# Weight ring split into separately placed high and low buffers with new padding, and the rotary table build moved later

A Trainium2 kernel in Tile, reviewed for correctness before it was run.

## The reference

~~~python
import math
import jax, jax.numpy as jnp
from jax import lax
import numpy as np
D_MODEL = 1024
BATCH = 1
SEQ = 512
DEPTH = 2
CONV_CH = D_MODEL // 2
CONV_GROUPS = 8
CONV_WIDTH = 31
MLA_HEADS = 8
QK_NOPE = 64
QK_ROPE = 32
V_HEAD = 64
Q_LORA = 384
KV_LORA = 256
ROPE_THETA = 10000.0
Q_BLOCK = 128
MIX_WIDTH = CONV_CH + MLA_HEADS * V_HEAD
IN_COLS = 2 * CONV_CH + Q_LORA + KV_LORA + QK_ROPE
POOL_WINDOWS = (2, 4, 8, 16)
POOL_GROUPS = len(POOL_WINDOWS)
POOL_GROUP = D_MODEL // POOL_GROUPS
D_FF = 2816
FFN_CONV = 3
EPS = 1e-6
N_EVEN = (DEPTH + 1) // 2
N_ODD = DEPTH // 2
kernel_name = "hybrid_conv_mla_pool_convffn"
def rmsnorm(x, g):
    xf = x.astype(jnp.float32)
    y = xf * lax.rsqrt(jnp.mean(xf * xf, axis=-1, keepdims=True) + EPS)
    return (y * g.astype(jnp.float32)).astype(x.dtype)
def layernorm(x, g, b):
    xf = x.astype(jnp.float32)
    mu = jnp.mean(xf, axis=-1, keepdims=True)
    var = jnp.mean(jnp.square(xf - mu), axis=-1, keepdims=True)
    y = (xf - mu) * lax.rsqrt(var + EPS)
    return (y * g.astype(jnp.float32) + b.astype(jnp.float32)).astype(x.dtype)
def causal_dwconv(x, w, b):
    K, C = w.shape
    y = lax.conv_general_dilated(
        x, w[:, None, :].astype(x.dtype), window_strides=(1,), padding=[(K - 1, 0)],
        dimension_numbers=("NWC", "WIO", "NWC"), feature_group_count=C)
    return y + b.astype(x.dtype)
def rope_tables(positions):
    inv_freq = 1.0 / (ROPE_THETA ** (jnp.arange(0, QK_ROPE, 2, dtype=jnp.float32) / QK_ROPE))
    ang = positions.astype(jnp.float32)[..., None] * inv_freq
    return jnp.cos(ang), jnp.sin(ang)
def apply_rope(x, cos, sin):
    xf = x.astype(jnp.float32)
    x1, x2 = jnp.split(xf, 2, axis=-1)
    return jnp.concatenate([x1 * cos - x2 * sin, x1 * sin + x2 * cos], axis=-1).astype(x.dtype)
def mla_attention(qn, qr, kn, kr, v):
    S = qn.shape[1]
    scale = 1.0 / math.sqrt(QK_NOPE + QK_ROPE)
    outs = []
    for i in range(S // Q_BLOCK):
        q0, k_end = i * Q_BLOCK, (i + 1) * Q_BLOCK
        s = (jnp.einsum("bqhd,bkhd->bhqk", qn[:, q0:k_end], kn[:, :k_end])
             + jnp.einsum("bqhr,bkr->bhqk", qr[:, q0:k_end], kr[:, :k_end]))
        s = s.astype(jnp.float32) * scale
        mask = (q0 + jnp.arange(Q_BLOCK))[:, None] >= jnp.arange(k_end)[None, :]
        s = jnp.where(mask, s, jnp.finfo(jnp.float32).min)
        p = jax.nn.softmax(s, axis=-1).astype(v.dtype)
        outs.append(jnp.einsum("bhqk,bkhd->bqhd", p, v[:, :k_end]))
    o = jnp.concatenate(outs, axis=1)
    return o.reshape(o.shape[0], S, MLA_HEADS * V_HEAD)
def conv_mla_mixer(h, cos, sin, w_in, conv_w, conv_b, conv_ln_g, conv_ln_b,
                   q_norm_g, w_uq, kv_norm_g, w_ukv, w_out):
    B, S, _ = h.shape
    proj = h @ w_in
    c0 = 2 * CONV_CH
    a, g = proj[..., :CONV_CH], proj[..., CONV_CH:c0]
    u = a * jax.nn.sigmoid(g)
    u = causal_dwconv(u, conv_w, conv_b)
    u = jax.nn.silu(layernorm(u, conv_ln_g, conv_ln_b))
    cq = proj[..., c0:c0 + Q_LORA]
    ckv = proj[..., c0 + Q_LORA:c0 + Q_LORA + KV_LORA]
    kr = proj[..., c0 + Q_LORA + KV_LORA:]
    q = (rmsnorm(cq, q_norm_g) @ w_uq).reshape(B, S, MLA_HEADS, QK_NOPE + QK_ROPE)
    qn, qr = q[..., :QK_NOPE], q[..., QK_NOPE:]
    qr = apply_rope(qr, cos[:, :, None, :], sin[:, :, None, :])
    kr = apply_rope(kr, cos, sin)
    kv = (rmsnorm(ckv, kv_norm_g) @ w_ukv).reshape(B, S, MLA_HEADS, QK_NOPE + V_HEAD)
    kn, v = kv[..., :QK_NOPE], kv[..., QK_NOPE:]
    o = mla_attention(qn, qr, kn, kr, v)
    return jnp.concatenate([u, o], axis=-1) @ w_out
def pool_mixer(h, pool_w, pool_scale):
    B, S, _ = h.shape
    hf = h.astype(jnp.float32).reshape(B, S, POOL_GROUPS, POOL_GROUP)
    t = jnp.arange(S)
    pooled = []
    for gi, w in enumerate(POOL_WINDOWS):
        xg = hf[:, :, gi]
        cs = jnp.cumsum(xg, axis=1)
        lag = jnp.pad(cs, ((0, 0), (w, 0), (0, 0)))[:, :S]
        cnt = jnp.minimum(t + 1, w).astype(jnp.float32)[None, :, None]
        pooled.append((cs - lag) / cnt - xg)
    p = jnp.stack(pooled, axis=2).astype(h.dtype)
    y = jnp.einsum("bsgc,gcd->bsgd", p, pool_w).reshape(B, S, D_MODEL)
    return y * pool_scale
def conv_ffn(h, w_up, ffn_conv_w, ffn_conv_b, w_down):
    uv = h @ w_up
    u, v = uv[..., :D_FF], uv[..., D_FF:]
    u = causal_dwconv(u, ffn_conv_w, ffn_conv_b)
    return (jax.nn.silu(u) * v) @ w_down
def setup_inputs(seed: int = 0) -> dict:
    key = jax.random.key(seed)
    ks = iter(jax.random.split(key, 40))
    f32 = jnp.float32
    def nrm(shape, fan_in):
        return jax.random.normal(next(ks), shape, f32) * (fan_in ** -0.5)
    def gain(shape):
        return 1.0 + 0.02 * jax.random.normal(next(ks), shape, f32)
    def bias(shape):
        return 0.02 * jax.random.normal(next(ks), shape, f32)
    x = jax.random.normal(next(ks), (BATCH, SEQ, D_MODEL), f32)
    offsets = jax.random.randint(next(ks), (BATCH, 1), 0, 1024, dtype=jnp.int32)
    positions = offsets + jnp.arange(SEQ, dtype=jnp.int32)[None, :]
    E, O, L = N_EVEN, N_ODD, DEPTH
    return {
        "x": x,
        "positions": positions,
        "norm_mix_e": gain((E, D_MODEL)),
        "w_in": nrm((E, D_MODEL, IN_COLS), D_MODEL),
        "conv_w": nrm((E, CONV_WIDTH, CONV_CH), CONV_WIDTH),
        "conv_b": bias((E, CONV_CH)),
        "conv_ln_g": gain((E, CONV_CH)),
        "conv_ln_b": bias((E, CONV_CH)),
        "q_norm_g": gain((E, Q_LORA)),
        "w_uq": nrm((E, Q_LORA, MLA_HEADS * (QK_NOPE + QK_ROPE)), Q_LORA),
        "kv_norm_g": gain((E, KV_LORA)),
        "w_ukv": nrm((E, KV_LORA, MLA_HEADS * (QK_NOPE + V_HEAD)), KV_LORA),
        "w_out": nrm((E, MIX_WIDTH, D_MODEL), MIX_WIDTH),
        "norm_mix_o": gain((O, D_MODEL)),
        "pool_w": nrm((O, POOL_GROUPS, POOL_GROUP, POOL_GROUP), POOL_GROUP),
        "pool_scale": gain((O, D_MODEL)),
        "norm_ffn": gain((L, D_MODEL)),
        "w_up": nrm((L, D_MODEL, 2 * D_FF), D_MODEL),
        "ffn_conv_w": nrm((L, FFN_CONV, D_FF), FFN_CONV),
        "ffn_conv_b": bias((L, D_FF)),
        "w_down": nrm((L, D_FF, D_MODEL), D_FF),
        "final_norm": gain((D_MODEL,)),
    }
def reference(x, positions, norm_mix_e, w_in, conv_w, conv_b, conv_ln_g, conv_ln_b,
              q_norm_g, w_uq, kv_norm_g, w_ukv, w_out, norm_mix_o, pool_w, pool_scale,
              norm_ffn, w_up, ffn_conv_w, ffn_conv_b, w_down, final_norm):
    cos, sin = rope_tables(positions)
    for l in range(DEPTH):
        if l % 2 == 0:
            e = l // 2
            h = rmsnorm(x, norm_mix_e[e])
            x = x + conv_mla_mixer(h, cos, sin, w_in[e], conv_w[e], conv_b[e],
                                   conv_ln_g[e], conv_ln_b[e], q_norm_g[e], w_uq[e],
                                   kv_norm_g[e], w_ukv[e], w_out[e])
        else:
            o = l // 2
            h = rmsnorm(x, norm_mix_o[o])
            x = x + pool_mixer(h, pool_w[o], pool_scale[o])
        h = rmsnorm(x, norm_ffn[l])
        x = x + conv_ffn(h, w_up[l], ffn_conv_w[l], ffn_conv_b[l], w_down[l])
    return rmsnorm(x, final_norm)
_drawn_inputs = setup_inputs
def setup_inputs(seed=0):
    import zlib
    import numpy as np
    out = dict(_drawn_inputs(seed))
    spreads = {}
    factors = {'norm_mix_e': 5.066,
     'conv_b': 15.982,
     'conv_ln_g': 71.815,
     'conv_ln_b': 81.901,
     'q_norm_g': 8.0,
     'kv_norm_g': 8.0,
     'norm_mix_o': 36.251,
     'pool_scale': 41.488,
     'norm_ffn': 13.082,
     'ffn_conv_b': 19.75,
     'final_norm': 20.335}
    for name, (base, spread) in spreads.items():
        noise = np.random.default_rng([zlib.crc32(name.encode()), seed]).standard_normal(out[name].shape)
        drawn = base * np.exp(spread * noise) if base else spread * noise
        out[name] = __import__('jax').numpy.asarray(drawn.astype(out[name].dtype))
    for name, factor in factors.items():
        out[name] = (out[name] * factor).astype(out[name].dtype)
    return out
~~~

## The kernel before

This version passed the check below.

~~~python
import math
from contextlib import ExitStack
import concourse.bass as bass
import concourse.tile as tile
from concourse import mybir
from concourse._compat import with_exitstack
F32 = mybir.dt.float32
F32R = mybir.dt.float32r
I32 = mybir.dt.int32
AF = mybir.ActivationFunctionType
ALU = mybir.AluOpType
AX = mybir.AxisListType
P = 128
S = 512
DM = 1024
KD = DM // P
DFF = 2816
NF = DFF // P
HEADS = 8
CW = 31
EPS = 1e-6
SCALE = 1.0 / math.sqrt(96.0)
NEG = -3.0e36
WINDOWS = (2, 4, 8, 16)
BIG = 1.5 * 2.0**23
HUGE = 1.5 * 2.0**34
TURN_LIMIT = 0.4999999
RSQRT_MAGIC = float(0x5F3759DF)
C_NE, C_CB, C_LG, C_LB, C_QG, C_KG, C_NO, C_PS, C_NF, C_FN = 0, 8, 12, 16, 20, 23, 25, 33, 41, 57
C_CW = 65
C_FW = C_CW + CW * 4
C_FB = C_FW + 2 * 3 * NF
N_COL = C_FB + 2 * NF
WARM = 40
PE_TAPS = 16
W_PAD, T_PAD, R_PAD = 48, 80, 184
GLU, LAT, BLK, END = 3, 4, 2, 0
@with_exitstack
def kernel_body(
    ctx: ExitStack,
    tc: tile.TileContext,
    xT: bass.AP,
    pos: bass.AP,
    cols: bass.AP,
    w_in0: bass.AP,
    w_in1: bass.AP,
    w_uq: bass.AP,
    w_ukv: bass.AP,
    w_out: bass.AP,
    pool_w: bass.AP,
    w_up: bass.AP,
    w_down: bass.AP,
    turns: bass.AP,
    squares: bass.AP,
    mask: bass.AP,
    bands: bass.AP,
    out: bass.AP,
):
    nc = tc.nc
    act, dve, pool, pe = nc.scalar, nc.vector, nc.gpsimd, nc.tensor
    p_c = ctx.enter_context(tc.tile_pool(name="consts", bufs=1))
    p_x = ctx.enter_context(tc.tile_pool(name="resid", bufs=KD))
    p_w = ctx.enter_context(tc.tile_pool(name="weights", bufs=3))
    p_t = ctx.enter_context(tc.tile_pool(name="temps", bufs=8))
    p_s = ctx.enter_context(tc.tile_pool(name="small", bufs=16))
    p_d = ctx.enter_context(tc.tile_pool(name="bounce", bufs=1, space=bass.MemoryType.DRAM))
    p_ps = ctx.enter_context(tc.tile_pool(name="psum", bufs=6, space=bass.MemoryType.PSUM))
    count = [0]
    def uid(s):
        count[0] += 1
        return f"{s}{count[0]}"
    def bank():
        return p_ps.tile([P, S], F32, tag="ps", name=uid("ps"))
    def aux(tag="aux"):
        return p_ps.tile([P, S], F32, tag=tag, bufs=1, name=uid(tag))
    def temp():
        return p_t.tile([P, 2 + S], F32, tag="t", name=uid("t"))[:, :S]
    def small(n=4, dt=F32):
        return p_s.tile([P, 8], dt, tag=f"s{dt}", name=uid("s"))[:, :n]
    def split(dst, src):
        i = act.copy(dst[0], src)
        dve.tensor_tensor(dst[1], src, dst[0].bitcast(F32), op=ALU.subtract)
        return i
    def split_scaled(dst, src, scale):
        act.activation(dst[0], src, AF.Copy, scale=scale)
        dve.scalar_tensor_tensor(
            dst[1], src, scale, dst[0].bitcast(F32), op0=ALU.mult, op1=ALU.subtract
        )
    def mm3(ps, a, b, start, stop):
        pe.matmul(ps, a[0], b[0], start=start, stop=False)
        pe.matmul(ps, a[0], b[1], start=False, stop=False)
        pe.matmul(ps, a[1], b[0], start=False, stop=stop)
    def pair(t, lo=0, hi=S):
        if isinstance(t, tuple):
            return t[0][:, lo:hi], t[1][:, lo:hi]
        return t[:, 0, lo:hi], t[:, 1, lo:hi]
    def halves(pl, tag, n, bufs):
        hl = [[pl.tile([P, S], F32R, tag=tag + i, bufs=bufs, name=uid(tag + i)) for _ in range(n)]
              for i in "hl"]
        return list(zip(*hl))
    def part(w, i, n=P):
        return w[0][:, i * n : (i + 1) * n], w[1][:, i * n : (i + 1) * n]
    def rows_of(t, a, b):
        return t[a:b, 0, :], t[a:b, 1, :]
    stream = (
        [(w_in0[k], 512) for k in range(KD)]
        + [(w_in1[m], 1024) for m in (4, 5, 6, 7, 8, 9, 0, 1, 2, 3)]
        + [(w_uq[0], 768), (w_ukv[0], 1024), (w_ukv[1], 1024)]
        + [(w_uq[i], 768) for i in (1, 2, 3)]
        + [(w_out[i], 1024) for i in (0, 1, 2, 4, 5, 6, 3, 7)]
    )
    for l in range(2):
        if l:
            stream += [(pool_w[i], 1024) for i in range(2)]
        stream += [(w_up[2 * NF * l + i], 1024) for i in range(2 * NF)]
        stream += [(w_down[NF * l + i], 1024) for i in range(NF)]
    raws, ready = [], []
    p_w.tile([P, W_PAD], F32, tag="pad", bufs=1, name="w_pad")
    given = [0]
    def fetch():
        src, n = stream[len(raws)]
        raw = p_w.tile([P, 1024], F32, tag="raw", name=uid("raw"))[:, :n]
        nc.sync.dma_start(raw, src)
        raws.append(raw)
    def prepare():
        i = len(ready)
        if i == len(raws):
            fetch()
        n = stream[i][1]
        hi = p_w.tile([P, 1024], F32R, tag="hi", name=uid("hi"))[:, :n]
        lo = p_w.tile([P, 1024], F32R, tag="lo", name=uid("lo"))[:, :n]
        copied = split((hi, lo), raws[i])
        raws[i] = None
        ready.append((hi, lo))
        return copied
    def weights(ahead=1):
        given[0] += 1
        while len(ready) < min(given[0] + ahead, len(stream)):
            prepare()
        w = ready[given[0] - 1]
        ready[given[0] - 1] = None
        return w
    idle = p_c.tile([P, P], mybir.dt.bfloat16, name="idle")
    dve.memset(idle, 0.0)
    p_t.tile([P, T_PAD], F32, tag="pad", bufs=1, name="t_pad")
    misc = p_s.tile([P, 24], F32, tag="misc", bufs=1, name="misc")
    spare, floor, q_scale = misc[:, 0:1], misc[:, 4:8], misc[:, 8:12]
    mv = misc[:, 12:20].rearrange("p (a b) -> p a b", b=2)
    dve.memset(spare, 1.0)
    act.activation(spare, spare, AF.Copy)
    ps = bank()
    for _ in range(WARM):
        pe.matmul(ps[:, :P], idle, idle, start=True, stop=True)
    col = p_c.tile([P, N_COL], F32, name="col")
    nc.sync.dma_start(col[:, :C_CW], cols[:, :C_CW])
    def c(i):
        return col[:, i : i + 1]
    sq = p_c.tile([P, 3, P], F32, name="sq")
    ident, ones, fold_kr = sq[:, 0, :], sq[:, 1, :], sq[:, 2, :]
    causal = p_c.tile([P, S], F32, name="causal")
    held = []
    def behind(i):
        held[:] = [i]
    def rsqrt(v, n=4):
        t, y, w = small(n, I32), small(n), small(n)
        dve.tensor_scalar(t, v.bitcast(I32), 1, None, op0=ALU.logical_shift_right)
        dve.tensor_scalar(
            y.bitcast(I32), t, -1.0, RSQRT_MAGIC, op0=ALU.mult, op1=ALU.add
        )
        for _ in range(3):
            dve.tensor_tensor(w, y, y, op=ALU.mult)
            dve.scalar_tensor_tensor(w, w, -0.5, v, op0=ALU.mult, op1=ALU.mult)
            last = dve.scalar_tensor_tensor(y, w, 1.5, y, op0=ALU.add, op1=ALU.mult)
        behind(last)
        return y
    class Squares:
        def __init__(self, n, engine=None):
            self.n, self.parts, self.engine = n, [], engine or pool
        def add(self, src, last=False):
            t = p_t.tile([P, S], F32, tag="sqr", bufs=3, name=uid("sqr"))
            act.activation(t, src, AF.Square)
            if self.parts and not last:
                self.engine.tensor_tensor(self.parts[0], self.parts[0], t, op=ALU.add)
            else:
                self.parts.append(t)
    def rstd(stats, blocks=range(4), floor=None, keep=None):
        ps = aux()
        nb = len(blocks)
        v = small(nb * len(stats))
        for k, st in enumerate(stats):
            for i, b in enumerate(blocks):
                at = 2 * (nb * k + i)
                for n, t in enumerate(st.parts):
                    pe.matmul(
                        ps[:, at : at + 2], t[:, b * P : (b + 1) * P], ones[:, 0:2],
                        start=n == 0, stop=n == len(st.parts) - 1,
                    )
            cols_of = ps[:, 2 * nb * k : 2 * nb * (k + 1) : 2]
            vk = v[:, nb * k : nb * (k + 1)]
            if floor is None:
                dve.tensor_scalar(vk, cols_of, 1.0 / st.n, EPS, op0=ALU.mult, op1=ALU.add)
            else:
                dve.scalar_tensor_tensor(
                    vk, cols_of, 1.0 / st.n, floor, op0=ALU.mult, op1=ALU.add
                )
        if keep is not None:
            dve.tensor_scalar(keep, v, EPS, None, op0=ALU.mult)
        return rsqrt(v, nb * len(stats))
    def spread_bank(r, blocks=2, tag="aux"):
        ps = aux(tag)
        for i in range(blocks):
            d = p_t.tile([P, P], F32, tag="diag", bufs=3, name=uid("d"))
            dve.tensor_scalar(d, ident, r[:, i : i + 1], None, op0=ALU.mult)
            pe.matmul(ps[:, i * P : (i + 1) * P], ones, d, start=True, stop=True)
        return ps[:, : blocks * P]
    def spread(r, dst):
        act.copy(dst, spread_bank(r, 4))
    def rows_tile():
        return p_t.tile([P, S], F32, tag="rows", bufs=2, name=uid("rows"))
    p_pad = tc.alloc_tile_pool(name="pad", bufs=1, side="right")
    p_pad.tile([P, R_PAD], F32, name="pad")
    p_m = tc.alloc_tile_pool(name="mixer", bufs=1, side="left", reuse_waits="tile")
    p_xg = tc.alloc_tile_pool(name="xg0", bufs=KD, side="right", reuse_waits="tile")
    def xg_tiles(pl):
        return halves(pl, "xg", KD, KD)
    x = []
    xg = xg_tiles(p_xg)
    stat = Squares(DM)
    for k in range(KD):
        xk = p_x.tile([P, S], F32, tag="x", name=uid("x"))
        nc.sync.dma_start(xk, xT[k * P : (k + 1) * P, :])
        x.append(xk)
        fetch()
        if k < 3:
            opened = prepare()
        split_scaled(pair(xg[k]), xk, c(C_NE + k))
    nc.sync.dma_start(sq, squares)
    nc.sync.dma_start(col[:, C_CW:], cols[:, C_CW:])
    pos_i = p_t.tile([P, 64], I32, tag="rope_i", bufs=1, name="pos_i")
    nc.sync.dma_start(pos_i, pos)
    dig = p_t.tile([P, 6], F32, tag="rope_d", bufs=1, name="dig")
    nc.sync.dma_start(dig, turns)
    nc.sync.dma_start(causal, mask)
    ah = p_t.tile([P, 64], F32R, tag="rope_h", bufs=1, name="ah")
    rt = temp().rearrange("p (j t) -> p j t", t=64)
    pr, rd = (
        p_m.tile([P, 2, S], F32, tag="k", bufs=2, name=uid("rope"))
        .rearrange("p a b -> p (a b)")[:, :640].rearrange("p (j t) -> p j t", t=64)
        for _ in range(2)
    )
    ang, al, yt, yc, rr = (rt[:, i, :] for i in range(5))
    trig = rt[:, 5:8, :]
    ctab = [p_m.tile([P, S], F32, name=f"ctab{e}") for e in range(2)]
    ktab = p_m.tile([P, S], F32, tag="q", bufs=3, name="ktab")
    def fold(v, r, m):
        dve.tensor_scalar(r, v, m, -m, op0=ALU.add, op1=ALU.add)
        dve.tensor_tensor(v, v, r, op=ALU.subtract)
    def rotary():
        dve.tensor_copy(yt, pos_i)
        dve.tensor_scalar(ang, yt, dig[:, 0:1], None, op0=ALU.mult)
        dve.tensor_copy(ah, ang)
        dve.tensor_tensor(al, ang, ah.bitcast(F32), op=ALU.subtract)
        for j in range(5):
            d = dig[:, 1 + j : 2 + j]
            dve.tensor_scalar(pr[:, 2 * j, :], ah.bitcast(F32), d, None, op0=ALU.mult)
            dve.tensor_scalar(pr[:, 2 * j + 1, :], al, d, None, op0=ALU.mult)
        fold(pr, rd, HUGE)
        fold(pr, rd, BIG)
        dve.tensor_reduce(yt, pr.rearrange("p j t -> p t j"), axis=AX.X, op=ALU.add)
        fold(yt, rr, BIG)
        dve.tensor_scalar(yc, yt, 0.25, None, op0=ALU.add)
        fold(yc, rr, BIG)
        for v in (yt, yc):
            dve.tensor_scalar(v, v, -TURN_LIMIT, TURN_LIMIT, op0=ALU.max, op1=ALU.min)
        for i, (v, s) in enumerate(((yc, 1.0), (yt, -1.0), (yt, 1.0))):
            act.activation(trig[:, i, :], v, AF.Sin, scale=s * 2.0 * math.pi)
        bounce = p_d.tile([64, S], F32, name="rope_rows")
        for g, i in enumerate((0, 0, 1, 2)):
            nc.sync.dma_start(
                bounce[g * 16 : (g + 1) * 16, :].rearrange("f (b t) -> (f b) t", b=8),
                trig[:, i, :],
            )
        pool.memset(ctab[0][0:64, :], 1.0)
        pool.memset(ctab[1][64:128, :], 1.0)
        nc.sync.dma_start(ctab[0][64:128, :], bounce)
        nc.sync.dma_start(ctab[1][0:64, :], bounce)
        nc.sync.dma_start(ktab[0:64, :], bounce)
        nc.sync.dma_start(ktab[64:128, :], bounce)
    with tc.issue_after(opened.ins):
        for k in range(KD):
            stat.add(x[k])
    acc4 = [bank() for _ in range(4)]
    for k in range(KD):
        w = weights(2)
        for m in range(4):
            mm3(acc4[m], part(w, m), pair(xg[k]), k == 0, k == KD - 1)
        if k == 5:
            r0 = rstd([stat], keep=floor)
    rows0 = rows_tile()
    spread(r0, rows0)
    rotary()
    def project():
        w = weights()
        ps = bank()
        for k in range(KD):
            mm3(ps, part(w, k), pair(xg[k]), k == 0, k == KD - 1)
        return ps
    u, ys, work, pe_work = [], [], [], []
    def conv(m):
        cw = C_CW + CW * m
        side = p_m.tile([P, S], F32, tag="side", bufs=4, name=uid("side"))
        ys.append(side)
        st = {}
        def open_acc():
            st["acc"] = aux("conv")
            act.activation(
                st["acc"], u[m][:, CW - 1 : CW - 1 + S], AF.Identity,
                bias=c(C_CB + m), scale=c(cw + CW - 1),
            )
        def pe_tap(j):
            if j == 0:
                st["acc"] = aux()
            d = p_m.tile([P, P], F32, tag="tapped", bufs=4, name=uid("tap"))
            pool.tensor_scalar(d, ident, c(cw + j), None, op0=ALU.mult)
            pe.matmul(st["acc"], d, u[m][:, j : j + S], start=j == 0, stop=j == PE_TAPS - 1)
        def tap(j):
            while m == 3 and pe_work:
                pe_work.pop(0)()
            if not st:
                open_acc()
            i = dve.scalar_tensor_tensor(
                st["acc"], u[m][:, j : j + S], c(cw + j), st["acc"],
                op0=ALU.mult, op1=ALU.add,
            )
            if held:
                tc.add_manual_dep(
                    i.ins, held.pop().ins.name,
                    mybir.DependencyInfo(
                        mybir.DependencyClass.NoSync, mybir.DependencyReason.DATA
                    ),
                    reason="background",
                )
        def close():
            bias = c(C_CB + m) if m == 3 else 0.0
            act.activation(side, st["acc"], AF.Identity, bias=bias, scale=1.0)
        n_pe = PE_TAPS if m == 3 else 0
        pe_work.extend((lambda j=j: pe_tap(j)) for j in range(n_pe))
        work.extend((lambda j=j: tap(j)) for j in range(n_pe, CW if m == 3 else CW - 1))
        work.append(close)
    def pump(nd, np_=0):
        for _ in range(min(np_, len(pe_work))):
            pe_work.pop(0)()
        for _ in range(min(nd, len(work))):
            work.pop(0)()
    def glu(ps_a, ps_g):
        t = temp()
        dve.tensor_tensor(t, ps_g, rows0, op=ALU.mult)
        s = temp()
        act.activation(s, t, AF.Sigmoid)
        if len(u) == 3:
            act.activation(spare, s[:, 0:1], AF.Exp)
        dve.tensor_tensor(s, s, rows0, op=ALU.mult)
        ut = p_m.tile([P, 640], F32, tag="u", bufs=4, name=uid("u"))[:, : CW - 1 + S]
        pool.memset(ut[:, : CW - 1], 0.0)
        dve.tensor_tensor(ut[:, CW - 1 :], ps_a, s, op=ALU.mult)
        u.append(ut)
        conv(len(u) - 1)
    def s4():
        return p_m.tile([P, 2, S], F32R, tag="s4", bufs=8, name=uid("s4"))
    glu(acc4[0], acc4[1])
    glu(acc4[2], acc4[3])
    def latent(n, gain, width):
        parts, stat = [], Squares(width, dve)
        for m in range(n):
            ps = project()
            parts.append(s4())
            split_scaled(pair(parts[m]), ps, c(gain + m))
            stat.add(ps)
            pump(LAT)
        return parts, stat
    cq, stat_q = latent(3, C_QG, 384)
    ckv, stat_kv = latent(2, C_KG, 256)
    ps = project()
    dve.tensor_tensor(ktab, ktab, rows0, op=ALU.mult)
    kt = temp()
    dve.tensor_tensor(kt, ps, ktab, op=ALU.mult)
    r = rstd([stat_q, stat_kv], floor=floor)
    r_q, r_kv = r[:, 0:4], r[:, 4:8]
    dve.tensor_scalar(q_scale, r_q, SCALE, None, op0=ALU.mult)
    for _ in range(2):
        ps_a = project()
        pump(GLU)
        ps_g = project()
        glu(ps_a, ps_g)
        pump(GLU)
    p_xg.release()
    p_a = tc.alloc_tile_pool(name="attn", bufs=1, side="right", reuse_waits="tile")
    keys = [p_m.tile([P, 2, S], F32, tag="k", bufs=2, name=f"keys{i}") for i in range(2)]
    def keys_of(hp):
        ps = bank()
        for k in range(2):
            mm3(ps, part(wk, k * 4 + hp), pair(ckv[k]), k == 0, k == 1)
        if hp == 0:
            spread(r_kv, rows_kv)
        ks = keys[hp % 2]
        for e in range(2):
            a, b = e * 64, e * 64 + 64
            dve.tensor_tensor(ks[a:b, e, :], ps[a:b, :], rows_kv[a:b, :], op=ALU.mult)
    qs, probs, pts, sums, att = {}, {}, {}, {}, []
    wq = [None]
    def queries(h):
        e = h % 2
        if e == 0:
            wq[0] = weights()
        ps = bank()
        for k in range(3):
            mm3(ps, part(wq[0], e * 3 + k), pair(cq[k]), k == 0, k == 2)
        q = p_m.tile([P, S], F32, tag="q", bufs=3, name=uid("q"))
        dve.tensor_tensor(q, ps, ctab[e], op=ALU.mult)
        qs[h] = q
    def scores(h):
        q, key = qs.pop(h), keys[h // 2 % 2][:, h % 2, :]
        pb = p_a.tile([P, 1280], F32, tag="prob", bufs=3, name=uid("prob"))
        mx, nb, ls = small(), small(), small()
        blocks, at = [], 0
        for i in range(4):
            w = (i + 1) * P
            ps = bank()
            pe.matmul(ps[:, :w], q[:, i * P : (i + 1) * P], key[:, :w], start=True, stop=True)
            p = pb[:, at : at + w]
            at += w
            dve.tensor_tensor_reduce(
                out=p, in0=ps[:, :w], in1=causal[:, S - w :], scale=1.0,
                scalar=-3.0e38, op0=ALU.add, op1=ALU.max, accum_out=mx[:, i : i + 1],
            )
            blocks.append(p)
            if i % 2:
                two = slice(i - 1, i + 1)
                dve.scalar_tensor_tensor(
                    nb[:, two], mx[:, two], -1.0, q_scale[:, two], op0=ALU.mult, op1=ALU.mult
                )
                for n in (i - 1, i):
                    act.activation(
                        blocks[n], blocks[n], AF.Exp, bias=nb[:, n : n + 1],
                        scale=q_scale[:, n : n + 1], accum_out=ls[:, n : n + 1],
                    )
            pump(BLK, i % 2)
        dve.reciprocal(ls, ls)
        for i in range(4):
            act.activation(blocks[i], blocks[i], AF.Copy, scale=ls[:, i : i + 1])
        probs[h] = blocks
        sums[h] = ls[:, 3:4]
    def transposes(h):
        blocks = probs.pop(h)
        pt = p_a.tile([P, 1280], F32, tag="pt", bufs=2, name=uid("pt"))
        at, views = 0, []
        for js in ((0,), (1, 3), (2,)):
            ps = bank()
            n = 0
            for j in js:
                views.append((j, pt[:, at + n : at + n + S - j * P]))
                for i in range(j, 4):
                    pe.transpose(ps[:, n : n + P], blocks[i][:, j * P : (j + 1) * P], ident)
                    n += P
            act.copy(pt[:, at : at + n], ps[:, :n])
            at += n
        pts[h] = [v for _, v in sorted(views, key=lambda v: v[0])]
    def values(h):
        hp, e = h // 2, h % 2
        if e == 0:
            att.append(s4())
        ps = bank()
        for j, pt in enumerate(pts.pop(h)):
            pe.matmul(
                ps[:, j * P :], vals[j][:, hp * P : (hp + 1) * P], pt,
                start=j == 0, stop=j == 3,
            )
        a = e * 64
        split(rows_of(att[hp], a, a + 64), ps[a : a + 64, :])
    rows_kv = rows_tile()
    queries(0)
    queries(1)
    ps = bank()
    pe.matmul(ps, fold_kr, kt, start=True, stop=True)
    for ks in keys:
        act.copy(ks[64:128, 0, :], ps[64:128, :])
        act.copy(ks[0:64, 1, :], ps[0:64, :])
    wk = weights()
    keys_of(0)
    wv = weights()
    vals = []
    for j in range(4):
        ps = bank()
        for k in range(2):
            mm3(ps, pair(ckv[k], j * P, (j + 1) * P), part(wv, k, S), k == 0, k == 1)
        v = p_a.tile([P, S], F32, tag="v", bufs=4, name=uid("v"))
        act.activation(v, ps, AF.Copy, scale=r_kv[:, j : j + 1])
        vals.append(v)
    for h in range(HEADS):
        scores(h)
        if h % 2 == 0 and h + 2 < HEADS:
            keys_of(h // 2 + 1)
        if h >= 1:
            transposes(h - 1)
        if h + 2 < HEADS:
            queries(h + 2)
        if h >= 2:
            values(h - 2)
        pump(END)
    pump(200, 200)
    accs = []
    def half(mp, ts, ks, first, w):
        if first and ks[0] == 0:
            accs.extend((bank(), bank()))
        for k in ks:
            for m in range(2):
                mm3(
                    accs[2 * mp + m], part(w, k * 2 + m), pair(ts[k]),
                    first and k == 0, not first and k == 3,
                )
    last_sum = sums[HEADS - 1]
    values(HEADS - 2)
    w0 = weights()
    half(0, att, (0, 1, 2), True, w0)
    transposes(HEADS - 1)
    act.activation(spare, last_sum, AF.Silu)
    w1 = weights()
    half(1, att, (0, 1, 2), True, w1)
    yts = []
    for i in range(4):
        ps = aux(("aux", "conv")[i % 2])
        for m in range(4):
            pe.transpose(ps[:, m * P : (m + 1) * P], ys[m][:, i * P : (i + 1) * P], ident)
        st = p_s.tile([P, 6], F32, tag="bn", bufs=2, name=uid("bn"))
        dve.bn_stats(out=st, in_=ps)
        dve.bn_aggr(out=mv[:, i, :], in_=st)
        yn = temp()
        act.copy(yn, ps)
        yts.append(yn)
    values(HEADS - 1)
    half(0, att, (3,), True, w0)
    half(1, att, (3,), True, w1)
    v = small()
    dve.tensor_scalar(v, mv[:, :, 1], EPS, None, op0=ALU.add)
    r_ln = rsqrt(v)
    for i in range(4):
        dve.tensor_scalar(
            yts[i], yts[i], mv[:, i, 0:1], r_ln[:, i : i + 1],
            op0=ALU.subtract, op1=ALU.mult,
        )
    us = []
    w2 = weights()
    for m in range(4):
        if m % 2 == 0:
            half(2, att, (m, m + 1), True, w2)
        ps = aux(("aux", "conv")[m % 2])
        for i in range(4):
            pe.transpose(ps[:, i * P : (i + 1) * P], yts[i][:, m * P : (m + 1) * P], ident)
        t = temp()
        act.activation(t, ps, AF.Silu, bias=c(C_LB + m), scale=c(C_LG + m))
        um = s4()
        split(pair(um), t)
        us.append(um)
    p_a.release()
    p_xg = tc.alloc_tile_pool(name="xg1", bufs=KD, side="right", reuse_waits="tile")
    xg = xg_tiles(p_xg)
    stat = Squares(DM)
    def residual(ps, m, gain, scale=None, apart=False):
        if scale is None:
            dve.tensor_tensor(x[m], ps, x[m], op=ALU.add)
        else:
            dve.scalar_tensor_tensor(x[m], ps, scale, x[m], op0=ALU.mult, op1=ALU.add)
        apart = apart and m == KD - 1
        if apart:
            stat.add(x[m], last=True)
        if gain is not None:
            split_scaled(pair(xg[m]), x[m], c(gain + m))
        if not apart:
            stat.add(x[m])
    ws = [weights(0), weights(0), weights(0)]
    for k in range(4):
        for m in range(6):
            mm3(accs[m], part(ws[m // 2], k * 2 + m % 2), pair(us[k]), False, k == 3)
    for m in range(6):
        residual(accs[m], m, C_NF)
    half(3, att, range(4), True, weights())
    half(3, us, range(4), False, weights())
    for m in (6, 7):
        residual(accs[m], m, C_NF)
    p_m.release()
    p_g = tc.alloc_tile_pool(name="gate", bufs=NF, side="left", reuse_waits="tile")
    def gslots(n):
        return halves(p_g, "g", n, NF)
    def up(layer):
        rows = rows_tile()
        fw = C_FW + layer * 3 * NF
        gs, slots = [], gslots(NF)
        def gate(f, pu, pv):
            ut = p_t.tile([P, 2 + S], F32, tag="t", name=uid("t"))
            pool.memset(ut[:, 0:2], 0.0)
            dve.tensor_tensor(ut[:, 2 : 2 + S], pu, rows, op=ALU.mult)
            a = temp()
            act.activation(
                a, ut[:, 2 : 2 + S], AF.Identity,
                bias=c(C_FB + layer * NF + f), scale=c(fw + 2 * NF + f),
            )
            for j in range(2):
                dve.scalar_tensor_tensor(
                    a, ut[:, j : j + S], c(fw + j * NF + f), a, op0=ALU.mult, op1=ALU.add
                )
            act.activation(a, a, AF.Silu)
            b = temp()
            dve.tensor_tensor(b, pv, rows, op=ALU.mult)
            dve.tensor_tensor(b, a, b, op=ALU.mult)
            split(pair(slots[f]), b)
            gs.append(slots[f])
        wu, wv = weights(), weights()
        pu, pv = bank(), bank()
        for k in range(KD):
            mm3(pu, part(wu, k), pair(xg[k]), k == 0, k == KD - 1)
            mm3(pv, part(wv, k), pair(xg[k]), k == 0, k == KD - 1)
        held = [(pu, pv)]
        for f in range(1, NF):
            pu = project()
            if f == 2:
                spread(r, rows)
            pv = project()
            held.append((pu, pv))
            if f == 1:
                r = rstd([stat])
            else:
                while held:
                    gate(len(gs), *held.pop(0))
        return gs
    def down(gs, gain):
        nonlocal stat
        stat = Squares(DM)
        ws = {}
        for m in range(KD):
            if m == KD - 1 and gain is None:
                return last_down(gs, ws)
            ps = bank()
            for f in range(NF):
                n = m * NF + f
                if n % 8 == 0:
                    ws[n // 8] = weights()
                mm3(ps, part(ws[n // 8], n % 8), pair(gs[f]), f == 0, f == NF - 1)
            residual(ps, m, gain, apart=True)
            if gain is None:
                act.activation(x[m], x[m], AF.Copy, scale=c(C_FN + m))
    def last_down(gs, ws):
        m, H = KD - 1, S // 2
        done = p_t.tile([P, S], F32, tag="sqr", bufs=3, name=uid("sqr"))
        stat.parts.append(done)
        def finish(h, rows):
            a, b = h * H, (h + 1) * H
            copy = temp()[:, :H]
            act.copy(copy, rows)
            os = [t for pair_ in gslots(2) for t in pair_]
            for lo, eng, queue in (
                (0, dve, nc.sync), (6, pool, nc.scalar), (2, dve, nc.sync), (4, dve, nc.sync)
            ):
                o = os.pop(0).bitcast(F32).rearrange("p (m t) -> p m t", t=H)
                r = rows if eng is dve else copy
                for k in range(2):
                    eng.tensor_tensor(o[:, k, :], x[lo + k][:, a:b], r, op=ALU.mult)
                queue.dma_start(
                    out[lo * P : (lo + 2) * P, a:b].rearrange("(m p) t -> p m t", p=P), o
                )
        def last_rstd():
            v, y, w = small(2), small(2), small(2)
            for i in range(2):
                ps = (rest[i])[:, 0:2]
                pe.matmul(ps, done[:, (2 + i) * P : (3 + i) * P], ones[:, 0:2], start=False, stop=True)
                dve.tensor_scalar(
                    v[:, i : i + 1], ps[:, 0:1], 1.0 / DM, EPS, op0=ALU.mult, op1=ALU.add
                )
            act.activation(y, v, AF.Sqrt)
            dve.reciprocal(y, y)
            dve.tensor_tensor(w, y, y, op=ALU.mult)
            dve.scalar_tensor_tensor(w, w, -0.5, v, op0=ALU.mult, op1=ALU.mult)
            dve.scalar_tensor_tensor(y, w, 1.5, y, op0=ALU.add, op1=ALU.mult)
            return y
        for h in range(2):
            a, b = h * H, (h + 1) * H
            ps = bank()
            for f in range(NF):
                n = m * NF + f
                if n // 8 not in ws:
                    ws[n // 8] = weights()
                g = pair(gs[f], a, b)
                mm3(ps[:, :H], part(ws[n // 8], n % 8), g, f == 0, f == NF - 1)
                if h and f == 2:
                    r = rstd([stat], (0, 1))
                if h and f == 9:
                    finish(0, spread_bank(r))
                if h and f == 12:
                    rest = [aux(t) for t in ("aux", "conv")]
                    for i in range(2):
                        pe.matmul(
                            rest[i][:, 0:2], stat.parts[0][:, (2 + i) * P : (3 + i) * P],
                            ones[:, 0:2], start=True, stop=False,
                        )
            xm = x[m][:, a:b]
            dve.tensor_tensor(xm, ps[:, :H], xm, op=ALU.add)
            dve.tensor_tensor(done[:, a:b], xm, xm, op=ALU.mult)
            act.activation(xm, xm, AF.Copy, scale=c(C_FN + m))
            if h == 0:
                act.activation(spare, xm[:, 0:1], AF.Sqrt, scale=0.0)
        finish(1, spread_bank(last_rstd()))
    gs = up(0)
    down(gs, C_NO)
    firsts, mids = gslots(2), gslots(2)
    raw = p_w.tile([P, 1024], F32, tag="raw", name="band_raw")
    nc.sync.dma_start(raw, bands[:, 0:1024])
    for i in range(2):
        split(firsts[i], raw[:, i * S : (i + 1) * S])
    for i in range(2):
        raw = p_w.tile([P, 1024], F32, tag="raw", name=uid("band_raw"))[:, :768]
        nc.sync.dma_start(raw, bands[:, 1024 + 768 * i : 1792 + 768 * i])
        for n in range(2):
            act.copy(mids[i][n][:, :384], raw[:, n * 384 : (n + 1) * 384])
    zs, zps, zslots = [], [], gslots(8)
    for h in range(2):
        w = weights()
        for i in range(4):
            ps = aux("conv") if (h, i) == (0, 3) else bank()
            for g in range(2):
                for k in range(2):
                    mm3(
                        ps[:, g * 256 : (g + 1) * 256],
                        pair(xg[4 * h + 2 * g + k], i * P, (i + 1) * P),
                        part(w, 2 * g + k, 256), k == 0, k == 1,
                    )
            zps.append((i, ps))
            if (h, i) == (0, 2):
                r = rstd([stat])
            if (h, i) >= (0, 2):
                while zps:
                    i, ps = zps.pop(0)
                    z = zslots[len(zs)]
                    split_scaled(pair(z), ps, r[:, i : i + 1])
                    zs.append(z)
    stat = Squares(DM)
    p_xg.release()
    p_xg = tc.alloc_tile_pool(name="xg2", bufs=KD, side="right", reuse_waits="tile")
    xg = xg_tiles(p_xg)
    for m in range(KD):
        g, h = m // 2, m // 4
        ps = bank()
        for i in (0, 2, 1, 3):
            z = pair(zs[4 * h + i], (m % 4) * P, (m % 4 + 1) * P)
            q0 = min(i * P, 256)
            o = ps[:, q0 : q0 + 256]
            if i == 0:
                b, b_lo = part(firsts[g // 2], g % 2, 256)
            else:
                b0 = 0 if i == 3 else P
                b = mids[g // 2][g % 2][:, b0 : b0 + 256]
            pe.matmul(o, z[0], b, start=i == 0, stop=False)
            pe.matmul(o, z[1], b, start=False, stop=i == 3)
            if i == 0:
                pe.matmul(o, z[0], b_lo, start=False, stop=False)
        residual(ps, m, C_NF + KD, c(C_PS + m))
    gs = up(1)
    down(gs, None)
    p_xg.release()
    p_pad.release()
    p_g.release()
def layout(inputs):
    import numpy as np
    a = {k: np.asarray(v) for k, v in inputs.items()}
    f32 = np.float32
    def tiles(w, n=1024):
        return np.ascontiguousarray(w.reshape(-1, P, n))
    def by_col(w):
        K, M = w.shape
        return w.reshape(K // P, P, M // P, P).transpose(2, 1, 0, 3)
    o = {}
    o["xT"] = np.ascontiguousarray(a["x"][0].T)
    o["pos"] = np.ascontiguousarray(np.tile(a["positions"].reshape(8, 64), (16, 1)))
    cols = [
        v.reshape(-1, P)
        for v in (
            a["norm_mix_e"], a["conv_b"], a["conv_ln_g"], a["conv_ln_b"], a["q_norm_g"],
            a["kv_norm_g"], a["norm_mix_o"], a["pool_scale"], a["norm_ffn"], a["final_norm"],
            a["conv_w"][0].T.reshape(4, P, CW).transpose(0, 2, 1), a["ffn_conv_w"],
            a["ffn_conv_b"],
        )
    ]
    o["cols"] = np.ascontiguousarray(np.concatenate(cols, 0).T)
    w = a["w_in"][0]
    ag = [w[:, i * P : (i + 1) * P] for i in range(8)]
    o["w_in0"] = tiles(np.concatenate([ag[0], ag[4], ag[1], ag[5]], 1), 512)
    kr = w[:, 1664:1696]
    kr = np.concatenate([kr, kr[:, 16:], kr[:, :16]], 1)
    cq, ckv = w[:, 1024:1408], w[:, 1408:1664]
    rest = np.concatenate([ag[2], ag[6], ag[3], ag[7], cq, ckv, kr, kr], 1)
    o["w_in1"] = tiles(by_col(rest))
    w = a["w_uq"][0].reshape(384, HEADS, 96)
    nope, rope = w[:, :, :64], w[:, :, 64:]
    rope = np.concatenate([rope, rope[:, :, 16:], rope[:, :, :16]], 2)
    w = np.concatenate([nope, rope], 2)
    w[:, 1::2] = np.concatenate([rope, nope], 2)[:, 1::2]
    w = w.reshape(3, P, 4, 2, P).transpose(2, 1, 3, 0, 4)
    o["w_uq"] = tiles(w, 768)
    w = a["w_ukv"][0].reshape(2, P, HEADS, 2, 64).transpose(3, 1, 0, 2, 4)
    o["w_ukv"] = tiles(w)
    w = a["w_out"][0].reshape(2, 4, P, 4, 256).transpose(0, 3, 2, 1, 4)[::-1]
    o["w_out"] = tiles(w)
    w = a["pool_w"][0].reshape(2, 2, 2, P, 256).transpose(0, 3, 1, 2, 4)
    o["pool_w"] = tiles(w)
    ups, downs = [], []
    for l in range(2):
        t = by_col(a["w_up"][l]).reshape(2, NF, P, 1024)
        ups.append(t.transpose(1, 0, 2, 3).reshape(2 * NF, P, 1024))
        t = a["w_down"][l].reshape(NF, P, KD, P).transpose(2, 0, 1, 3)
        t = t.reshape(NF, 8, P, P).transpose(0, 2, 1, 3)
        downs.append(t.reshape(NF, P, 1024))
    o["w_up"] = np.ascontiguousarray(np.concatenate(ups, 0))
    o["w_down"] = np.ascontiguousarray(np.concatenate(downs, 0))
    turns = np.zeros((P, 6), f32)
    freq = 1.0 / (f32(10000.0) ** (np.arange(0, 32, 2, dtype=f32) / f32(32)))
    turns[:, 0] = np.repeat(freq.astype(f32), 8)
    turns[:, 1:] = [float.fromhex(h) for h in (
        "0x1.45ep-3", "0x1.306p-15", "0x1.b9p-28", "0x1.c88p-39", "0x1.529fc2p-54")]
    o["turns"] = turns
    sq = np.zeros((P, 3, P), f32)
    sq[:, 0] = np.eye(P)
    sq[:, 1] = 1.0
    i = np.arange(P)
    sq[:, 2] = (i[:, None] < 64) & (i[:, None] % 32 == i[None, :] % 32)
    o["squares"] = sq
    m = np.zeros((P, S), f32)
    m[:, S - P :] = np.where(i[:, None] >= i[None, :], 0.0, NEG)
    o["mask"] = m
    b = np.zeros((P, 2560), f32)
    for g, w in enumerate(WINDOWS):
        t = np.arange(256)
        inside = (t[None, :] >= i[:, None]) & (t[None, :] < i[:, None] + w)
        eye = t[None, :] == i[:, None]
        b[:, g * 256 : (g + 1) * 256] = inside / np.minimum(t + 1, w)[None, :] - eye
        s = 1024 + g * 384 + P
        b[:, s : s + 256] = inside / w - eye
    o["bands"] = b
    return o
_OUTS = [((DM, S), "float32")]
def kernel(**inputs):
    import numpy as np
    import concourse.bacc as bacc
    from concourse.bass_utils import run_bass_kernel_spmd
    nc = bacc.Bacc("TRN2", target_bir_lowering=False, num_devices=1)
    arrays, args = {}, []
    for name, a in layout(inputs).items():
        arrays[f"in_{name}_dram"] = a
        args.append(
            nc.dram_tensor(
                f"in_{name}_dram", a.shape, mybir.dt.from_np(a.dtype), kind="ExternalInput"
            ).ap()
        )
    for i, (shape, dtype) in enumerate(_OUTS):
        dt = mybir.dt.from_np(np.dtype(dtype))
        args.append(nc.dram_tensor(f"out_{i}_dram", shape, dt, kind="ExternalOutput").ap())
    with tile.TileContext(nc) as tc:
        kernel_body(tc, *args)
    r = run_bass_kernel_spmd(nc, [arrays], core_ids=[0])
    return np.ascontiguousarray(r.results[0]["out_0_dram"].T)[None]
~~~

## The change

The change gives each of the three high/low weight buffer pairs its own single-buffer tag, taken in turn by stream index. Each pair then sits at a fixed address with a chosen pad after it, and the pad total is unchanged. It also moves the rotary table build behind the three query-latent projections. The vector and scalar engines can then reach the GLU and latent work earlier, while the tables are still ready before the key projection needs them.

~~~diff
--- before.py
+++ after.py
@@ -32,9 +32,10 @@
 C_FB = C_FW + 2 * 3 * NF
 N_COL = C_FB + 2 * NF
 WARM = 40
 PE_TAPS = 16
-W_PAD, T_PAD, R_PAD = 48, 80, 184
+OFFSETS = (16, 48, 32)
+W_PAD, T_PAD, R_PAD = 80, 16, 120
 GLU, LAT, BLK, END = 3, 4, 2, 0
 @with_exitstack
 def kernel_body(
     ctx: ExitStack,
@@ -115,8 +116,12 @@
         stream += [(w_up[2 * NF * l + i], 1024) for i in range(2 * NF)]
         stream += [(w_down[NF * l + i], 1024) for i in range(NF)]
     raws, ready = [], []
     p_w.tile([P, W_PAD], F32, tag="pad", bufs=1, name="w_pad")
+    for i, n in enumerate(OFFSETS):
+        for t in ("hi", "lo"):
+            p_w.tile([P, 1024], F32R, tag=f"{t}{i}", bufs=1, name=f"first_{t}{i}")
+        p_w.tile([P, n], F32, tag=f"pad{i}", bufs=1, name=f"w_pad{i}")
     given = [0]
     def fetch():
         src, n = stream[len(raws)]
         raw = p_w.tile([P, 1024], F32, tag="raw", name=uid("raw"))[:, :n]
@@ -126,10 +131,12 @@
         i = len(ready)
         if i == len(raws):
             fetch()
         n = stream[i][1]
-        hi = p_w.tile([P, 1024], F32R, tag="hi", name=uid("hi"))[:, :n]
-        lo = p_w.tile([P, 1024], F32R, tag="lo", name=uid("lo"))[:, :n]
+        hi, lo = (
+            p_w.tile([P, 1024], F32R, tag=f"{t}{i % 3}", bufs=1, name=uid(t))[:, :n]
+            for t in ("hi", "lo")
+        )
         copied = split((hi, lo), raws[i])
         raws[i] = None
         ready.append((hi, lo))
         return copied
@@ -297,9 +304,8 @@
         if k == 5:
             r0 = rstd([stat], keep=floor)
     rows0 = rows_tile()
     spread(r0, rows0)
-    rotary()
     def project():
         w = weights()
         ps = bank()
         for k in range(KD):
@@ -378,8 +384,9 @@
             stat.add(ps)
             pump(LAT)
         return parts, stat
     cq, stat_q = latent(3, C_QG, 384)
+    rotary()
     ckv, stat_kv = latent(2, C_KG, 256)
     ps = project()
     dve.tensor_tensor(ktab, ktab, rows0, op=ALU.mult)
     kt = temp()
~~~

## The check

The check is the build for the chip, then a run in the instruction-level simulator with its race detector on. The run must end, and the outputs must be finite and agree with the reference within bounds. The ways it can end:

A. it passes
B. a data race: two accesses to the same memory (SBUF, PSUM or DRAM) that nothing orders, a PSUM bank conflict among them
C. a semaphore race: a wait that different increments can meet, or an increment or clear that is not ordered with a wait and can change what the wait sees
D. deadlock or hang: instructions wait on each other for ever, whether the build finds the cycle, the simulator stops, or the run times out
E. NaN or inf turns up in an output or on the way
F. wrong values: finite, but they differ from the reference by more than the check allows
G. a read of memory that was never written or still holds another tile's data, or an access out of bounds
H. the build refuses the kernel: no space, an operand or instruction that the hardware rules do not allow, or a check of the builder such as low-precision accumulation
I. the chip stops the program with an error

## The review, before the run

**Weight slots, highest risk.** Before, `hi` and `lo` were tags with three interchangeable slots each, so a new tile took whichever slot was free. Now `tag=f"{t}{i % 3}", bufs=1` ties stream entry i to the slot of entry i-3. Entry i cannot be written until the last reader of i-3 is done. That is safe only if each entry is dead before the entry three places later is needed.

Stream indices are:
- 0–7: `w_in0`
- 8–17: `w_in1`
- 18: `w_uq[0]`
- 19: `w_ukv[0]`
- 20: `w_ukv[1]`
- 21–23: `w_uq[1..3]`
- 24–31: `w_out`

Consumption matches. The opening loop takes 0–7, the projections take 8–17, `queries(0)` takes 18, `wk = weights()` takes 19 and `wv` takes 20. `queries(2)`, `queries(4)` and `queries(6)` take 21, 22 and 23.

`wk` does not retire in order. `keys_of` reads it for hp = 0 before the head loop, then at h = 0, 2 and 4 through `keys_of(h // 2 + 1)`. Its last readers are the `keys_of(3)` matmuls at h = 4.

Entry 19 uses slot 19 % 3 = 1, and entry 22 uses 22 % 3 = 1. Entry 22 is prepared by the one-ahead rule when `queries(2)` calls `weights()`, and `queries(4)` needs it at h = 2. The chain is:
- The `queries(4)` matmuls read entry 22.
- The `split` that writes entry 22 needs `hi1` and `lo1`, which entry 19 holds until the `keys_of(3)` matmuls finish.
- The `keys_of(3)` matmuls write a `bank()` tile of tag `ps`. `queries(4)` takes its own `ps` tile earlier in the code. Tiles of one tag are first written in code order, so the `keys_of(3)` bank cannot be opened before the `queries(4)` bank.

That closes a cycle. Reordering other ready work does not break it, because both ends use tag `ps`. `scores(4)`, which precedes `keys_of(3)`, also needs the query from `queries(4)`. In the old version entry 22 could take the slot freed by `wv` (entry 20), so three shared slots were enough.

**Other weight lifetimes.**
- The opening loop with `weights(2)` keeps three consecutive entries live and retires them in order.
- `w0`, `w1`, `w2` are 24–26. Entry 27 is requested after the last code use of 24, and 28 and 29 likewise follow 25 and 26.
- The group `ws` (27–29) finishes before 30 is needed.
- `last_down` keeps the last three entries of the stream, on distinct slots.

**Placeholder tiles.** The `first_hi*`, `first_lo*` and pad tiles are never written or read. A slot is taken at first write, so they hold nothing back. The old pads were used the same way.

**Space.** The old pads are 48 + 80 + 184 = 312 floats. The new ones are 80 + 96 + 16 + 120 = 312. Each new pad is a multiple of 32 bytes, and the six high/low buffers keep their old total. The fit is tight but unchanged.

**Moved `rotary()`.**
- `ktab` is filled by DMA in `rotary()`, before `dve.tensor_tensor(ktab, ktab, rows0, ...)`.
- `ctab` is first read in `queries`.
- The `pr` and `rd` tiles of tag `k` are still written before `keys`, and `ktab` before the `q` tiles.
- `rt` takes one of eight `t` slots at its first write, after four GLU temporaries that are freed.
- The DRAM bounce write and read are tile-tracked.
- `rotary()` touches no PSUM, so `aux` and `conv` are unaffected.

**Races, numerics, uninitialised reads.** All semaphores come from Tile, and the arithmetic is the same. The generator in `prepare` yields `hi` then `lo` at the same shapes and dtype.

**Least trusted place:** the `i % 3` slot choice against the lifetime of `wk` across the head loop.

Chances: A 6%, B 1%, C 0.5%, D 89%, E 0.5%, F 1%, G 1%, H 1%, I 0%.

Forecast: D.

## The result

The version deadlocked.

~~~text
DeadlockException: Deadlock detected!
Tile hi195_1070 (needed by I-1072, InstTensorCopy from kernel.py::82) is waiting for a slot of tag 'hi1' of pool 'weights' (bufs=1); all of that tag's slots are held by hi155_912.
Tile raw358_1799 (needed by I-1800, InstDMACopy from kernel.py::128) is waiting for a slot of tag 'raw' of pool 'weights' (bufs=3); all of that tag's slots are held by raw194_1068, raw327_1650, raw336_1694.
Tile hi337_1696 (needed by I-1698, InstTensorCopy from kernel.py::82) is waiting for a slot of tag 'hi2' of pool 'weights' (bufs=1); all of that tag's slots are held by hi231_1225.
If the tiles on a line above must be live at the same time, raise bufs= for their tag or give some of them another tag.
  line 871, in kernel: with tile.TileContext(nc) as tc:
~~~

## The repair

A later version passed the same check. Against the failing version:

~~~diff
--- before.py
+++ after.py
@@ -33,7 +33,6 @@
 N_COL = C_FB + 2 * NF
 WARM = 40
 PE_TAPS = 16
-OFFSETS = (16, 48, 32)
 W_PAD, T_PAD, R_PAD = 80, 16, 120
 GLU, LAT, BLK, END = 3, 4, 2, 0
 @with_exitstack
@@ -117,10 +116,6 @@
         stream += [(w_down[NF * l + i], 1024) for i in range(NF)]
     raws, ready = [], []
     p_w.tile([P, W_PAD], F32, tag="pad", bufs=1, name="w_pad")
-    for i, n in enumerate(OFFSETS):
-        for t in ("hi", "lo"):
-            p_w.tile([P, 1024], F32R, tag=f"{t}{i}", bufs=1, name=f"first_{t}{i}")
-        p_w.tile([P, n], F32, tag=f"pad{i}", bufs=1, name=f"w_pad{i}")
     given = [0]
     def fetch():
         src, n = stream[len(raws)]
@@ -132,10 +127,8 @@
         if i == len(raws):
             fetch()
         n = stream[i][1]
-        hi, lo = (
-            p_w.tile([P, 1024], F32R, tag=f"{t}{i % 3}", bufs=1, name=uid(t))[:, :n]
-            for t in ("hi", "lo")
-        )
+        hi = p_w.tile([P, 1040], F32R, tag="hi", name=uid("hi"))[:, :n]
+        lo = p_w.tile([P, 1040], F32R, tag="lo", name=uid("lo"))[:, :n]
         copied = split((hi, lo), raws[i])
         raws[i] = None
         ready.append((hi, lo))
~~~

## Which parts matter

Each of these was run through the same check:

- only the part of the repair at lines 120 to 123 (from `for i, n in enumerate(OFFSETS):`) of the failing version: deadlocked, as before
- only the part of the repair at lines 135 to 138 (from `hi, lo = (`) of the failing version: was refused by the build ("ValueError: Not enough space for pool "xg0" with 32 kb per partition, max_allocated=0 in MemoryType.SB. There was 25.625 kb per partition left /   Pool allocated at kernel.py:228 /   line 870, in kernel: kernel_body(tc, *args)")
- the repair without its part at lines 36 to 36 (from `OFFSETS = (16, 48, 32)`) of the failing version: passed the check
- the repair without its part at lines 135 to 138 (from `hi, lo = (`) of the failing version: deadlocked, as before

## Why

**Cause.** In `prepare()`, `p_w.tile([P, 1024], F32R, tag=f"{t}{i % 3}", bufs=1, ...)` fixes stream entry i to the slots of entry i-3. Before the change, `hi` and `lo` were tags with three slots each, and a new entry could take any free one.

**Identifying the tiles.** Counting `uid` calls from the start of the body gives:
- `hi155` is entry 19, the `wk` weights, prepared inside `queries(0)`.
- `raw194` and `hi195` are entry 22, prepared when `queries(2)` calls `weights()` in trip h = 0.
- `hi231` is entry 23, prepared by `queries(4)` in trip h = 2.
- `raw327` is entry 25 (at `w0`), `raw336` and `hi337` are entry 26 (at `w1`), and `raw358` is entry 27 (at `w2`).

**Order in the code.**
1. The holder, entry 19, is read by `keys_of(0)` before the head loop. `keys_of(h // 2 + 1)` reads it again in trips h = 0, 2 and 4. Its last reader is `keys_of(3)` in trip h = 4.
2. The waiter, entry 22, is read first by `queries(4)` in trip h = 2. That comes before `keys_of(3)`.

Since 19 % 3 = 22 % 3 = 1, the first write of `hi195` must wait until `keys_of(3)` has read `hi155`. The bank of `queries(4)` is first written by matmuls that read entry 22. The bank of `keys_of(3)` has the same `ps` tag and comes later in code order, so it cannot be opened first. The cycle is closed.

**The other two lines follow from it.**
- `hi337` is entry 26 and 26 % 3 = 2, so it waits for entry 23 (`hi231`). The readers of entry 23, `queries(6)` and `queries(7)`, also lie behind `queries(4)` in `ps` order.
- Entries 22, 25 and 26 cannot be split, so their raw tiles fill the three `raw` slots. `raw358` is left waiting.

**Repair.** The lines that restore `tag="hi"` and `tag="lo"` remove the cycle. While `wk` keeps one slot, entry 22 can take the slot that `wv` (entry 20) gave up after `vals`, and entry 23 can take that of entry 21. This is a cure: the dependency is gone, and the check then runs the whole kernel. The repair without these lines deadlocked as before.

Those lines need the removal of the placeholder loop as well. Alone, they were refused for space: `xg0` wanted 32 kb and 25.625 kb was left. The loop still declared six 4 KiB tiles under the old tags, 24 KiB plus 384 bytes of pads, which exceeds the 6.375 kb shortfall. Removing the loop alone still deadlocked, so the placeholders were not the cause.

Deleting `OFFSETS` is tidying; the repair without it passed. The moved `rotary()` and the new `W_PAD, T_PAD, R_PAD` stay in the passing version and are not at fault.

**Not settled.** The message names waiters and holders, but not the edge that keeps `hi155` held. That edge, the `ps` order, is derived from the code. No run separates the width 1040 from the shared tag. With six slots it costs 6 × 16 = 96 floats, exactly what the removed pads (16 + 48 + 32) took. Three shared slots of width 1024 with the new pads were not run. Raising `bufs` on the split tags, as the tool suggests, was also not run.

## On a chip

No harm on a chip can follow from this version as it stands, because the deadlock is found while the kernel is built and no program is produced. It is still more than a checker's objection: with these slots, and with the tiles of tag `ps` first written in code order, the builder has no order that lets every instruction run. This rests on the tool message and the code; no run on a chip is shown.

## The review in hindsight

The review was right in both letter and mechanism. The deciding step was to test the weight lifetimes entry by entry: "`wk` does not retire in order."

It then computed 19 % 3 = 22 % 3 = 1. It placed `queries(4)` at h = 2 before `keys_of(3)` at h = 4, and closed the cycle through the first-write order of tag `ps`. The tool's first line, `hi195` waiting on `hi155`, is that pair.

It also saw why the older code worked, since entry 22 could take the slot freed by `wv`, and the repair goes back to that. Its clearance of the moved `rotary()` and the pad sum agrees with the passing version, which keeps both the move and the new pad constants. It did not follow the block onward to the `raw` ring and to entry 26, which the tool lists too, but those are consequences. No real flaw shows.

## What to carry to other kernels

When a tag with n interchangeable slots is split into n single-slot tags taken by index, each tile must be dead before the tile n places later is needed. Look for the entry that outlives its neighbours: here one weight tile was read in four places while later weights came and went. Compare its last reader with the first reader of the tile that inherits its slot, and include the first-write order of any other tag, such as PSUM banks, that both readers use. Placeholder tiles left under old tags still cost space, as the partial repair's refusal showed.
